# A change to a kernel

A Trainium2 kernel in raw Bass. Each change is traced through the code before it is run; then its result is given, and at the end why.

## The inputs

From the reference program:

~~~python
D_MODEL = 2048
BATCH = 1
SEQ = 256
DEPTH = 1
ML_HEADS = 8
ML_QK_DIM = D_MODEL // 2 // ML_HEADS
ML_V_DIM = D_MODEL // ML_HEADS
ML_QK_WIDTH = ML_HEADS * ML_QK_DIM
ML_WIDTH = ML_HEADS * ML_V_DIM
GATE_SOFTCAP = 15.0
DN_HEADS = 16
DN_HEAD_DIM = D_MODEL // DN_HEADS
DN_WIDTH = DN_HEADS * DN_HEAD_DIM
CONV_WIDTH = 4
CHUNK = 64
NORM_EPS = 1e-6
IN_SIZES = (ML_QK_WIDTH, ML_QK_WIDTH, ML_WIDTH, ML_WIDTH, ML_WIDTH, ML_HEADS, ML_HEADS,
            3 * DN_WIDTH, DN_WIDTH, DN_HEADS, DN_HEADS,
            D_MODEL, D_MODEL)
IN_DIM = sum(IN_SIZES)
OUT_DIM = ML_WIDTH + DN_WIDTH
GRID_W = 64
CTX_LEN = 256
MIX_WIDTH = D_MODEL
DA_HEADS = 8
DA_QK_DIM = 64
DA_V_DIM = 2 * DA_QK_DIM
DA_WIDTH = DA_HEADS * DA_V_DIM
NA_HEADS = 8
NA_HEAD_DIM = 128
NA_WIDTH = NA_HEADS * NA_HEAD_DIM
NA_WIN_ROWS = 8
NA_WIN_COLS = 16
Q_BLOCK = 128
ROPE_BASE = 10000.0
SUBLN_EPS = 1e-5
IN_COLS = 4 * DA_WIDTH + 4 * NA_WIDTH
NA_OFF = 4 * DA_WIDTH
_drawn_inputs = setup_inputs
def setup_inputs(seed=0):
    out = dict(first_inputs(seed))
    for name, value in second_inputs(seed + 1).items():
        if name != "x":
            out[name + "_2"] = value
    return out
def setup_inputs(seed=0):
    import zlib
    import numpy as np
    out = dict(_drawn_inputs(seed))
    spreads = {}
    factors = {'ml_i_bias': 8.0,
     'ml_norm_w': 8.0,
     'dn_norm_w': 4.661,
     'norm_g_2': 8.0,
     'b_mod_2': 4.325,
     'lam_q1_2': 64.0,
     'lam_k1_2': 64.0,
     'lam_q2_2': 6.157,
     'lam_k2_2': 5.509,
     'subln_g_2': 36.472,
     'rpb_2': 8.0,
     'final_g_2': 8.449}
    for name, (base, spread) in spreads.items():
        noise = np.random.default_rng([zlib.crc32(name.encode()), seed]).standard_normal(out[name].shape)
        drawn = base * np.exp(spread * noise) if base else spread * noise
        out[name] = __import__('jax').numpy.asarray(drawn.astype(out[name].dtype))
    for name, factor in factors.items():
        out[name] = (out[name] * factor).astype(out[name].dtype)
    return out
~~~

## The kernel

This version passes the check below. Parts that the changes do not touch are left out, as marked.

~~~python
from collections import namedtuple
from contextlib import ExitStack
import concourse.bass as bass
from concourse import mybir
F32 = mybir.dt.float32
F32R = mybir.dt.float32r
ALU = mybir.AluOpType
ACT = mybir.ActivationFunctionType
AX = mybir.AxisListType.X
T = 256
D = 2048
KT = D // 128
NEG = -1.0e30
KB = 1024
# ... lines 15 to 20 left out
        for kind in range(3):
# ... lines 22 to 41 left out
    for kind, col, mode in (("kaC", 1024, "ch"), ("vaC", 2048, "tok"), ("kbC", 5120, "ch"), ("vbC", 6144, "tok")):
        for m in range(2):
            t.append(Unit(kind, m, "w_in2", 0, col + 512 * m, mode, "u"))
    for kind, col, mode in (("kaX", 1024, "ch"), ("vaX", 2048, "tok"), ("qa", 0, "ch"), ("kbX", 5120, "ch"),
                            ("vbX", 6144, "tok"), ("qb", 4096, "ch"), ("sa", 3072, "tok"), ("sb", 7168, "tok")):
# ... lines 47 to 59 left out
def end(kind, n):
    return LAST[NUMBER[kind, n]]
class Steps:
    def __init__(self, sem, steps):
        self.sem, self.place, self.count = sem, {s: i for i, s in enumerate(steps)}, 0
        assert len(self.place) == len(steps)
    def at(self, step, k=0):
        return self.sem, k * len(self.place) + self.place[step] + 1
    def inc(self, step, k=0):
        self.count += 1
        assert self.at(step, k)[1] == self.count, (step, k, self.count)
        return self.sem, 1
# ... lines 72 to 78 left out
HA = (2, 3, 4, 5, 5, 6, 9, 9)
ML = (2, 6, 8, 10, 18, 25, 30)
H1 = (5, 6, 6, 6, 8, 8, 8, 10, 13, 17, 17, 18)
# ... lines 82 to 90 stand in the diff
        for k in range(count):
            plan[first + int(k / rate)].append(stage)
    def at(stage, first, slots):
        for k in slots:
            plan[first + k].append(stage)
# ... lines 96 to 99 left out
    for n in range(4):
        at(("mask", n), end("qkv", 3 * n + 2), MASK)
        at(("exp", n), end("qkv", 3 * n + 2), EXP)
        at(("quad", n), end("qkv", 3 * n + 2), QUAD if n < 3 else QUAD3)
    for k in range(12):
        at(("cv", k), end("qkv", k), CONVS if k % 3 < 2 else CONVS[:6])
    at("hb", end("dnz", 3), HB)
    for g in range(12):
        for i in range(8):
            steps("mod", 128 + 18 * g + 2 * i, 1)
        steps("mod", 128 + 18 * g + 17, 1)
    steps("mlrow", end("mlk", 0), 1)
# ... lines 112 to 118 stand in the diff
    for n in range(4):
        steps(("yae", n), end("ya", n), 5)
    at("h1", end("ya", 3), H1)
    at("hx", end("ya", 3), HX)
    for k, (kind, m) in enumerate((("kaX", 0), ("kaX", 1), ("qa", 0), ("qa", 1))):
        steps(("rope", k), end(kind, m) + 1, 1)
    at("atta", end("qa", 1), ATTA)
# ... lines 126 to 132 stand in the diff
    for name in PLAN[s]:
        if name in stages:
            next(stages[name], None)
def hybrid_program(nc, A, out):
    with ExitStack() as ctx:
        def sb(name, shape, dt=F32):
            return ctx.enter_context(nc.sbuf_tensor(name, shape, dt))
        def overlay(nbytes, *alts):
            got = {}
            for alt in alts:
                with ExitStack() as st:
                    used = 0
                    for name, shape, dt in alt:
                        got[name] = st.enter_context(nc.sbuf_tensor(name, shape, dt))
                        n = 4
                        for s in shape[1:]:
                            n *= s
                        used += n
                    assert used <= nbytes, (alt, used)
            ctx.enter_context(nc.sbuf_tensor("region_" + alts[0][0][0], [128, nbytes // 4], F32))
            return got
        def pad(n, k):
            return (n, [128, k * 256], F32)
        ident = sb("ident", [128, 128])
        ones = sb("ones", [128, 128])
# ... lines 158 to 172 left out
        modc = sb("modc", [128, 80])
# ... lines 174 to 190 left out
        U = overlay(32 * KB,
                    [("uH", [128, KT, T], F32R), ("uL", [128, KT, T], F32R)],
                    [("kTaX", [128, 8, T], F32), ("vaX", [128, 2, 1024], F32),
                     ("kTbX", [128, 8, T], F32), ("vbX", [128, 2, 1024], F32)],
                    [("oaH", [128, 8, T], F32R), ("oaL", [128, 8, T], F32R),
                     ("obH", [128, 8, T], F32R), ("obL", [128, 8, T], F32R)])
        R = overlay(80 * KB,
                    [("qk", [128, 8, T], F32), ("vv", [128, 4, T], F32),
                     ("yth", [128, 2, 4, T], F32),
                     ("E", [128, 4, 384], F32), ("PT", [128, 4, 384], F32), ("NT", [128, 4, 512], F32),
                     ("NB", [128, 32, 32], F32), ("X", [128, 8, 128], F32), ("XT", [128, 8, 128], F32),
                     ("XB", [128, 8, 32], F32), ("TB", [128, 8, 32], F32), ("Y6", [128, 8, 64], F32),
                     ("vt", [128, 2, 4, 128], F32),
                     ("sq0", [128, 4, T], F32), ("OB", [128, 2, D], F32)],
                    [pad("p8", 20), ("wsm", [128, KT, 48], F32), ("wsH", [128, KT, 128], F32R),
                     ("wsL", [128, KT, 128], F32R), ("rw", [128, 12, 256], F32)],
                    [pad("p9", 31), ("s_junk", [128, D], F32)],
                    [pad("p1", 64), ("xin", [128, 2, D], F32)],
# ... lines 209 to 215 stand in the diff
                    [pad("p4", 32), ("hres", [128, 2, D], F32),
                     ("tha", [128, 2, D], F32)],
                    [pad("p5", 32), ("OA", [128, 2, 1024], F32), ("qT2", [128, 8, T], F32),
                     ("kTaC", [128, 8, T], F32), ("vaC", [128, 2, 1024], F32),
                     ("kTbC", [128, 8, T], F32), ("vbC", [128, 2, 1024], F32)],
                    [pad("p6", 48), ("OB2", [128, 2, 1024], F32), ("SGb", [128, 2, 1024], F32),
                     ("xhat", [128, 2, D], F32)],
                    [("hfin", [128, 2, D], F32), ("res", [128, 2, D], F32), pad("p7", 32),
                     ("growb", [128, D], F32)])
        Z = overlay(16 * KB,
                    [("W1", [128, 4, 128], F32), ("U1", [128, 4, 128], F32), ("R2", [128, 4, 128], F32),
                     ("U2", [128, 4, 128], F32), ("NTd", [128, 8, 32], F32), ("sq1", [128, 4, T], F32)],
                    [("wm0", [128, 2, 512], F32), ("wm1", [128, 2, 512], F32), ("macc", [128, 2, 512], F32)],
                    [("cin", [128, 2, D], F32)],
# ... lines 230 to 236 stand in the diff
        qk, vv, yth, E, PT, NT, NB = (R[n] for n in ("qk", "vv", "yth", "E", "PT", "NT", "NB"))
        X, XT, XB, TB, Y6, vt, OB = (R[n] for n in ("X", "XT", "XB", "TB", "Y6", "vt", "OB"))
        squares = (R["sq0"], Z["sq1"])
        W1, U1, R2, U2, NTd = (Z[n][:, :, :] for n in ("W1", "U1", "R2", "U2", "NTd"))
        s_junk, wsm, wsH, wsL, rw, xin = (R[n] for n in ("s_junk", "wsm", "wsH", "wsL", "rw", "xin"))
        thb, yacc = R["thb"], R["yacc"]
        qT, kT, vml, hA, mth, mtmp, Em, PTm = (R[n] for n in ("qT", "kT", "vml", "hA", "mth", "mtmp", "Em", "PTm"))
        hres, tha = R["hres"], R["tha"]
        OA, qT2, kTaC, vaC, kTbC, vbC = (R[n] for n in ("OA", "qT2", "kTaC", "vaC", "kTbC", "vbC"))
        OB2, SGb, xhat = R["OB2"], R["SGb"], R["xhat"]
# ... lines 247 to 259 stand in the diff
        x_rows = A["x"].rearrange("b (t p) d -> p (b t) d", p=128)
        out_rows = out.rearrange("b (t p) d -> p (b t) d", p=128)
        rpb = A["rpb_by_offset"]
        mul, add, sub, mx, mn = ALU.mult, ALU.add, ALU.subtract, ALU.max, ALU.min
# ... lines 264 to 267 left out
        def four(bank):
            return bank[:, :].rearrange("p (h c) -> p h c", h=4)
        def half(bank, j):
            return bank[:, 256 * j:256 * j + 256]
        def sem(name):
            return ctx.enter_context(nc.semaphore(name))
        def steps(name, *names):
            return Steps(sem(name), names)
        x_in = [sem(f"x_in{n}") for n in range(4)]
        ident_in, vcol_in, rb_in, wsm_in = (sem(n + "_in") for n in ("ident", "vcol", "rb", "wsm"))
        mask_in, unit_in, perm_in, cos_in, sin_in, nmask_in, lam_in = (
            sem(n + "_in") for n in ("mask", "unit", "perm", "cos", "sin", "nmask", "lam"))
        raw_in = [sem(f"raw_in{b}") for b in range(NR)]
        wm_in = [sem(f"wm_in{b}") for b in range(2)]
        bias_in = [sem(f"bias_in{b}") for b in range(4)]
        cin_in, x2_in, fw_in, fg_in, h1_in = (sem(n + "_in") for n in ("cin", "x2", "fw", "fg", "h1"))
        spilled = [sem(f"spilled{i}") for i in range(2)]
        stored = [sem(f"stored{n}") for n in range(4)]
# ... lines 286 to 290 left out
        slot = steps("slot", "mm")
        tr_pe, tr_act, tr_dve = steps("tr_pe", "t"), steps("tr_act", "h"), steps("tr_dve", "k", "l")
        TU, THB, THA, TCTX, THX, TOA, TOB = 0, 8, 16, 24, 32, 40, 44
        def claim(e, bank, b, freed, *known):
            if bank[b] is not None and bank[b] not in known:
                e.wait_ge(*bank[b])
            bank[b] = freed
        def turn_pe(e, bank, base, src, pairs, *ready):
            for k in range(pairs):
                b = k % 4
                if k == 0:
                    for said in ready:
                        e.wait_ge(*said)
                claim(e, bank, b, tr_dve.at("l", base + k))
                for j in range(2):
                    for i in range(2):
                        t = e.transpose(SB[b][:, 256 * j + 128 * i:256 * j + 128 * i + 128],
                                        src[:, i, 128 * (2 * k + j):128 * (2 * k + j) + 128], ident[:, :])
                t.then_inc(*tr_pe.inc("t", base + k))
                yield
# ... lines 311 to 322 left out
        def turn_dve(e, base, H, L, pairs, scale, shift):
            for k in range(pairs):
                e.wait_ge(*tr_act.at("h", base + k))
                if shift:
                    if k:
                        e.wait_ge(*tr_dve.at("l", base + k - 1))
                    for j in range(2):
                        c = 2 * k + j
                        v = e.tensor_scalar(half(tsc, j), half(SB[k % 4], j), scale(c), shift(c), mul, add)
                    v.then_inc(*tr_dve.inc("k", base + k))
                    e.wait_ge(*tr_dve.at("k", base + k))
                    for j in range(2):
                        c = 2 * k + j
                        v = e.tensor_tensor(L[:, c, :], half(tsc, j), f32(H[:, c, :]), sub)
                    v.then_inc(*tr_dve.inc("l", base + k))
                else:
                    for j, name in enumerate(("k", "l")):
                        c = 2 * k + j
                        e.scalar_tensor_tensor(out=L[:, c, :], in0=half(SB[k % 4], j), scalar=scale(c),
                                               in1=f32(H[:, c, :]), op0=mul, op1=sub).then_inc(*tr_dve.inc(name, base + k))
                yield
# ... lines 344 to 350 left out
        rows_out = sem("rows_out")
# ... lines 352 to 381 left out
        def gates_act(e):
            e.wait_ge(wsm_in, 16)
            e.wait_ge(*zero.at("H"))
            for k in range(2):
                e.activation(spread(wsH, k), dense(wsm, k), ACT.Copy).then_inc(*g_act.inc(f"H{k}"))
# ... lines 387 to 391 left out
            e.activation(rw[BG, GB_, :], SB[0][BG, 0:256], ACT.Copy).then_inc(*g_act.inc("gb"))
            e.wait_ge(*g_act.at("t"))
            e.activation(rw[FG, IP, :], rw[IG, TT, :], ACT.Copy, scale=15.0).then_inc(*g_act.inc("ip"))
# ... lines 395 to 414 left out
        def gates_dve(e):
# ... lines 416 to 435 left out
            e.tensor_scalar(colBe[:, :, :], colBe[:, :, :], 1.0, None, add).then_inc(*g_dve.inc("b1"))
            e.wait_ge(*g_dve.at("b1"))
# ... lines 438 to 620 left out
        def conv_pe(e, bank, r):
            n, kind = divmod(r, 3)
            if kind < 2:
# ... lines 624 to 627 left out
                for b in range(2):
                    claim(e, bank, 2 + b, l2_act.at(f"ln{b}", m))
                    t = e.matmul(SB[2 + b][:, :], ones[:, :], squares[m % 2][:, 2 * b:2 * b + 2, :], start=True, stop=True,
                                 skip_group_check=True)
# ... lines 632 to 644 left out
        def quad_pe(e, bank, n):
# ... lines 646 to 652 left out
            for h in range(4):
# ... lines 654 to 659 left out
                e.matmul(SB[a + 1][:, 0:256], qk[:, 4 + h, 128:256], qk[:, h::4, 128:256], start=True, stop=True,
                         skip_group_check=True).then_inc(*qd_pe.inc(f"k{h}", n))
# ... lines 662 to 679 left out
            for m in range(8):
                c = slice(32 * m, 32 * m + 32)
                for B in range(2):
                    s = slice(64 * B + 32, 64 * B + 64)
                    p = e.matmul(SB[2 + B][64 * B:64 * B + 32, c], Y5[s, m, :], XT[s, m, s], start=True, stop=True,
                                 skip_group_check=True)
                p = e.matmul(SB[2][32:64, c], XT[32:64, m, 32:64], Y5[32:64, m, :], start=True, stop=True,
                             skip_group_check=True)
# ... lines 688 to 707 left out
            for h in range(4):
                m = e.matmul(SB[0][:, 128 * h:128 * h + 128], XT[:, 2 * h, :], vt[:, 0, h, :], start=True, stop=True,
                             skip_group_check=True)
# ... lines 711 to 714 left out
            for h in range(4):
                m = e.matmul(SB[1][:, 128 * h:128 * h + 128], NT[:, h, 128:256], W1[:, h, :], start=True, stop=True,
                             skip_group_check=True)
            m.then_inc(*qd_pe.inc("r", n))
            yield
            e.wait_ge(*qd_dve.at("R", n))
            claim(e, bank, 2, qd_dve.at("U2", n))
            for h in range(4):
                m = e.matmul(SB[2][:, 128 * h:128 * h + 128], XT[:, 2 * h + 1, :], R2[:, h, :], start=True, stop=True,
                             skip_group_check=True)
            m.then_inc(*qd_pe.inc("u", n))
            claim(e, bank, 3, qd_dve.at("o0", n))
            for h in range(4):
                m = e.matmul(SB[3][:, 128 * h:128 * h + 128], PT[:, h, 0:128], U1[:, h, :], start=True, stop=True,
                             skip_group_check=True)
# ... lines 730 to 748 left out
        def quad_act(e, n):
            for i in range(2):
                e.wait_ge(*qd_pe.at(f"tv{i}", n))
                if i == 0 and n:
                    e.wait_ge(*qd_dve.at("R", n - 1))
                e.activation(vt[:, i], SB[1 + i][:, :], ACT.Copy).then_inc(*qd_act.inc(f"vt{i}", n))
# ... lines 755 to 757 left out
            e.wait_ge(*qd_dve.at("p3", n))
# ... lines 759 to 783 left out
            e.activation(Y6[64:128, :, :], SB[0][64:128, :], ACT.Copy).then_inc(*qd_act.inc("y6", n))
# ... lines 785 to 792 left out
            e.activation(W1, four(SB[0]), ACT.Copy).then_inc(*qd_act.inc("W", n))
# ... lines 794 to 809 left out
        def quad_dve(e, n):
# ... lines 811 to 855 left out
            e.tensor_tensor(U1, four(SB[0]), be[0], mul).then_inc(*qd_dve.inc("U", n))
            yield
            e.wait_ge(*qd_pe.at("r", n))
            e.tensor_tensor(R2, four(SB[1]), vt[:, 1], add).then_inc(*qd_dve.inc("R", n))
            yield
            e.wait_ge(*qd_pe.at("u", n))
            e.tensor_tensor(U2[:, :, :], four(SB[2]), be[1], mul).then_inc(*qd_dve.inc("U2", n))
# ... lines 863 to 869 left out
        def decays_pool(e, n):
            e.dma_start(E[:, :, 0:256], rowGd[4 * n:4 * n + 4, :].partition_broadcast(128)).then_inc(rowG_in, 16)
# ... lines 872 to 881 left out
        def quad_pool(e, n):
# ... lines 883 to 903 left out
            if n < 3:
                e.wait_ge(*qd_dve.at("p3", n))
# ... lines 906 to 908 left out
        def dnz_act(e, n, banks):
            if n:
                e.wait_ge(*dz_dve.at("b1", n - 1))
# ... lines 912 to 915 left out
        def dnz_dve(e, n, banks):
            e.wait_ge(*qd_dve.at("o1", n))
            if n:
                e.wait_ge(*dz_dve.at("b1", n - 1))
# ... lines 920 to 929 left out
        def gate_b_act(e, n, banks):
# ... lines 931 to 934 left out
            for i in range(2):
                e.activation(thb[:, i, :], banks[i][:, :], ACT.Tanh, scale=0.5).then_inc(*gb_act.inc(f"t{i}", n))
        def out_b_dve(e, n, banks):
            e.wait_ge(*gb_act.at("t1", n))
            for i in range(2):
# ... lines 940 to 945 stand in the diff
        mv_pe, mv_act, mv_dve = steps("mv_pe", "o"), steps("mv_act", "q0", "q1"), steps("mv_dve", "d0", "d1")
# ... lines 947 to 958 stand in the diff
                    e.wait_ge(*ml_act.at("c", 4 * hf + 3))
                    e.wait_ge(*ml_dve.at("c", 4 * hf + 3))
# ... lines 961 to 976 stand in the diff
                    h = 4 * hf + k
                    claim(e, bank, 0, mq_dve.at("p", h), mq_dve.at("p", h - 1) if k else None)
                    e.matmul(SB[0][:, 0:256], kT[:, h, 0:128], qT[:, h, :], start=True, stop=True, skip_group_check=True)
                    e.matmul(SB[0][:, 256:384], kT[:, h, 128:256], qT[:, h, 128:256], start=True, stop=True,
                             skip_group_check=True).then_inc(*mq_pe.inc("s", h))
                yield
        def maxima_pool(e, h):
# ... lines 984 to 989 stand in the diff
        def mlstm_pool(e, hf):
            for k in range(5):
# ... lines 992 to 1083 left out
        def ml_z_dve(e, n, banks):
            q = MG.index(("mlz", n))
            if n:
                e.wait_ge(*mz_dve.at("b1", n - 1))
# ... lines 1088 to 1119 left out
        def lambda_pe(e, bank):
# ... lines 1121 to 1125 left out
            e.matmul(SB[0][:, 0:1], ones[0:1, :], lamt[:, 5:6], start=True, stop=True,
                     skip_group_check=True).then_inc(*lam_pe.inc("b"))
# ... lines 1128 to 1131 left out
        mod_dve = steps("mod_dve", *[f"{g}.{s}" for g in range(12) for s in
# ... lines 1133 to 1153 left out
        def modulate_dve(e):
            e.wait_ge(*cond_dve.at("s"))
            for g in range(12):
                for i in range(8):
# ... lines 1158 to 1161 left out
                    for k in range(2):
                        for v in range(heads_of(g)):
# ... lines 1164 to 1167 left out
                            else:
                                e.wait_ge(*mod_dve.at(f"{g}.{i}{0}{v}" if k else f"{g}.{i - 1}{1}{v}"))
                                w = e.scalar_tensor_tensor(out=a, in0=src, scalar=s, in1=a, op0=mul, op1=add)
                            w.then_inc(*mod_dve.inc(f"{g}.{i}{k}{v}"))
                    yield
                e.wait_ge(*mod_pe.at("s", g))
                for v in range(heads_of(g)):
                    c = (0, 48)[v] + 4 * g
                    e.tensor_tensor(modc[:, c:c + 4], SB[0][:, 4 * v:4 * v + 4], vcol[:, BM + 4 * g:BM + 4 * g + 4],
                                    add).then_inc(*mod_dve.inc(f"{g}.c{v}"))
# ... lines 1178 to 1199 left out
        def context_pool(e):
            e.wait_ge(*mod_dve.at("11.c0"))
# ... lines 1202 to 1205 left out
            e.dma_start(fw[:, :], A["final_norm_w"].partition_broadcast(128)).then_inc(fw_in, 16)
            yield
        def context_act(e):
# ... lines 1209 to 1218 left out
            e.activation(st[:, 32:34], st[:, 32:34], ACT.Ln, scale=1.0 / D, bias=eps[:, 0:1]).then_inc(*cx_act.inc("ln"))
# ... lines 1220 to 1246 left out
        ga_act = steps("ga_act", "t0", "t1")
# ... lines 1248 to 1375 left out
        def rope_pe(e, bank, k):
# ... lines 1377 to 1381 left out
            for b in range(2):
                claim(e, bank, b, rp_dve.at(f"s{b}", k))
                e.matmul(SB[b][:, :], perm[:, :], kc_part(kind, m, b), start=True, stop=True,
                         skip_group_check=True).then_inc(*rp_pe.inc(f"p{b}", k))
# ... lines 1386 to 1412 left out
        def attend_a_pe(e, bank):
            for n in range(18):
# ... lines 1415 to 1423 left out
                if n >= 2:
# ... lines 1425 to 1427 left out
                    for q in range(4):
                        v = (vaX, vaC)[q // 2][:, q % 2, 128 * h:128 * h + 128]
                        m = e.matmul(SB[3][:, 0:128], aT[:, n % 2, 128 * q:128 * q + 128], v, start=q == 0, stop=q == 3,
                                     skip_group_check=True)
                    m.then_inc(*aa_pe.inc(f"v{n - 2}"))
                if n < 16:
                    h, i = ITEMS[n]
                    for j in range(2):
                        claim(e, bank, j, aa_act.at(f"e{j}.{n}"))
                        for c in range(2):
                            m = e.matmul(half(SB[j], c), qT2[64 * j:64 * j + 64, h, 128 * i:128 * i + 128],
                                         (kTaX, kTaC)[c][64 * j:64 * j + 64, h, :], start=True, stop=True,
                                         skip_group_check=True)
                    m.then_inc(*aa_pe.inc(f"s{n}"))
                yield
        def attend_a_act(e):
            for n in range(18):
                if 1 <= n <= 16:
                    e.wait_ge(*aa_pe.at(f"t{n - 1}"))
                    e.activation(aT[:, (n - 1) % 2, :], SB[2][:, :], ACT.Copy).then_inc(*aa_act.inc(f"aT{n - 1}"))
# ... lines 1448 to 1464 left out
        def attend_a_dve(e):
            e.wait_ge(*lam_dve.at("c"))
            for n in range(18):
                if n >= 2:
                    h, i = ITEMS[n - 2]
                    e.wait_ge(*aa_act.at(f"q{n - 2}"))
                    e.tensor_copy(OA[:, i, 128 * h:128 * h + 128], SB[3][:, 0:128]).then_inc(*aa_dve.inc(f"o{n - 2}"))
                if n < 16:
# ... lines 1473 to 1476 left out
                    e.wait_ge(*aa_dve.at(f"m1.{n}"))
# ... lines 1478 to 1494 left out
        ab_pe = steps("ab_pe", *attention_names(16, ("s",), ("t",), ("v",)))
# ... lines 1496 to 1513 left out
        def attend_b_pe(e, bank):
            for n in range(18):
                if n == 0:
                    e.wait_ge(*kc_act.at("c", KC["qb", 1]))
                    e.wait_ge(*kc_dve.at("c", KC["qb", 1]))
                if 1 <= n <= 16:
# ... lines 1520 to 1524 left out
                    m.then_inc(*ab_pe.inc(f"t{n - 1}"))
                if n >= 2:
# ... lines 1527 to 1529 left out
                    for q in range(4):
                        v = (vbX, vbC)[q // 2][:, q % 2, 128 * h:128 * h + 128]
                        m = e.matmul(SB[3][:, 0:128], aT[:, n % 2, 128 * q:128 * q + 128], v, start=q == 0, stop=q == 3,
                                     skip_group_check=True)
                    m.then_inc(*ab_pe.inc(f"v{n - 2}"))
                if n < 16:
# ... lines 1536 to 1540 left out
                    m.then_inc(*ab_pe.inc(f"s{n}"))
                yield
        def attend_b_act(e):
            for n in range(18):
                if 1 <= n <= 16:
                    e.wait_ge(*ab_pe.at(f"t{n - 1}"))
                    e.activation(aT[:, (n - 1) % 2, :], SB[2][:, :], ACT.Copy).then_inc(*ab_act.inc(f"aT{n - 1}"))
                if n >= 2:
                    h, i = ITEMS[n - 2]
                    e.wait_ge(*ab_pe.at(f"v{n - 2}"))
# ... lines 1551 to 1559 left out
        def attend_b_dve(e):
            e.wait_ge(nmask_in, 16)
            for n in range(18):
                if n < 16:
# ... lines 1564 to 1569 left out
                    e.wait_ge(*ab_pe.at(f"s{n}"))
# ... lines 1571 to 1580 left out
        sa_dve, sb_dve = steps("sa_dve", "a0", "a1", "b0", "b1"), steps("sb_dve", "a0", "a1")
        ob_dve = steps("ob_dve", "x0", "x1")
        def silu_a_act(e, n, banks):
            if n:
                e.wait_ge(*sa_dve.at("b1", n - 1))
# ... lines 1586 to 1589 left out
        def silu_a_dve(e, n, banks):
            e.wait_ge(*(sa_dve.at("b1", n - 1) if n else aa_dve.at("n1")))
            for i in range(2):
                e.wait_ge(*sg_act.at(f"t{i}", n))
                e.scalar_tensor_tensor(out=SGb[:, i, 512:1024], in0=SGb[:, i, 0:512], scalar=1.0, in1=banks[i][:, :],
                                       op0=add, op1=mul).then_inc(*sa_dve.inc(f"a{i}", n))
            for i in range(2):
                s = OA[:, i, 512 * n:512 * n + 512]
                e.wait_ge(*sa_dve.at(f"a{i}", n))
                e.scalar_tensor_tensor(out=s, in0=SGb[:, i, 512:1024], scalar=0.5 * 0.8, in1=s, op0=mul,
                                       op1=mul).then_inc(*sa_dve.inc(f"b{i}", n))
        def silu_b_act(e, n, banks):
            if n == 0:
                e.wait_ge(*sa_dve.at("b1", 1))
# ... lines 1604 to 1612 left out
        def silu_b_pool(e):
            e.wait_ge(*slot.at("mm", end("sb", 1)))
# ... lines 1615 to 1617 left out
        def sub_col(c):
            return col(SUB)
        def one_col(c):
            return ones[:, 0:1]
        def gated_b_dve(e):
            e.wait_ge(*ab_act.at("o15"))
            e.wait_ge(*sb_dve.at("a1", 1))
            for i in range(2):
                e.scalar_tensor_tensor(out=OB2[:, i, :], in0=SGb[:, i, :], scalar=0.5, in1=OB2[:, i, :], op0=mul,
                                       op1=mul).then_inc(*ob_dve.inc(f"x{i}"))
            yield
            yield from turn_dve(e, TOB, obH, obL, 4, one_col, None)
# ... lines 1630 to 1632 left out
        def gated_b_pe(e, bank):
            yield
            yield from turn_pe(e, bank, TOB, OB2, 4, ob_dve.at("x1"))
        def gated_b_pool(e):
# ... lines 1637 to 1663 stand in the diff
        fin_dve = steps("fin_dve", "ss", "var", "inv", "w2", "wv", "w3", "rstd", "y0", "y1")
        def out_act(e, n, banks):
            s = slice(512 * n, 512 * n + 512)
            if n == 3:
                e.activation(st[:, 62:63], eps[:, 0:1], ACT.Sqrt).then_inc(*fin_act.inc("warm"))
            for i in range(2):
# ... lines 1670 to 1684 stand in the diff
                out_scale_dve(e, n)
        def out_scale_dve(e, n):
            s = slice(512 * n, 512 * n + 512)
            for i in range(2):
                e.wait_ge(*of_act.at(f"q{i}", n))
                e.tensor_tensor(res[:, i, s], res[:, i, s], fg[:, s], mul).then_inc(*fm_dve.inc(f"m{i}", n))
        def last_act(e):
# ... lines 1692 to 1694 left out
            e.wait_ge(*fm_dve.at("m1", 3))
            for j in range(2):
                r = res[:, 0, 1024 * j:1024 * j + 1024]
                e.activation(r, r, ACT.Copy, scale=st[:, 60:61]).then_inc(*fin_act.inc(f"y{j}"))
                e.wait_ge(*fin_act.at(f"y{j}"))
                e.dma_start(out_rows[:, 0, 1024 * j:1024 * j + 1024], r).then_inc(stored[j], 16)
        def last_dve(e):
# ... lines 1702 to 1705 left out
            e.tensor_scalar(rs[:, 0:2], st[:, 60:62], 1.0 / D, 1e-6, mul, add).then_inc(*fin_dve.inc("var"))
# ... lines 1707 to 1712 left out
        def split_act(e, s):
# ... lines 1714 to 1716 left out
            e.activation(WH[s % NH][:, :, :], raw[s % NR][:, :, :], ACT.Copy).then_inc(*wh.inc("WH", s))
# ... lines 1718 to 1747 left out
        def product_pe(e, s):
# ... lines 1749 to 1758 left out
            for k in range(2):
                H, L, c = moving(unit, 2 * i + k)
                for n, (x, w) in enumerate(((H, WH[h]), (L, WH[h]), (H, WL[h]))):
                    first, last = i == 0 and k == 0 and n == 0, i == 7 and k == 1 and n == 2
                    if unit.mode == "tok":
                        for j in range(2):
                            m = e.matmul(banks[j][:, :], x[:, c, 128 * j:128 * j + 128], w[:, k, :], start=first, stop=last,
                                         skip_group_check=True)
# ... lines 1767 to 1826 left out
        def _(e):
# ... lines 1828 to 1839 left out
            for j in range(2):
                e.wait_ge(*fin_dve.at(f"y{j}"))
                e.dma_start(out_rows[:, 1, 1024 * j:1024 * j + 1024],
                            res[:, 1, 1024 * j:1024 * j + 1024]).then_inc(stored[2 + j], 16)
# ... lines 1844 to 1846 left out
        def _(e):
            e.dma_start(ident[:, :], A["c_ident"]).then_inc(ident_in, 16)
# ... lines 1849 to 1853 left out
            stages = {"u": turn_act(e, TU, uH, 8, lambda c: col(NW + c), None), "gates": gates_act(e),
# ... lines 1855 to 1859 left out
                      "oa": turn_act(e, TOA, oaH, 4, sub_col, None), "ob": gated_b_act(e)}
# ... lines 1861 to 1875 left out
        def _(e):
            e.memset(ones[:, :], 1.0).then_inc(*init.inc("ones"))
# ... lines 1878 to 1882 left out
            stages = {"u": turn_dve(e, TU, uH, uL, 8, lambda c: col(NW + c), None), "gates": gates_dve(e),
                      "cond": condition_dve(e), "hb": turn_dve(e, THB, hH, hL, 8, lambda c: col(DNW), None),
                      "ha": turn_dve(e, THA, hH, hL, 8, lambda c: col(MLW + c), None), "lam": lambda_dve(e),
# ... lines 1886 to 1892 stand in the diff
            stages.update({("yae", n): out_a_dve(e, n) for n in range(4)})
            stages.update({("rope", k): rope_dve(e, k) for k in range(4)})
            take_turns(stages, -1)
# ... lines 1896 to 1902 left out
        def _(e):
# ... lines 1904 to 1907 left out
                                    (sinT[:, :], "c_sin", sin_in), (nmask[:, :], "c_nmask", nmask_in),
                                    (lamr[:, :, :], "c_lam", lam_in)):
                e.dma_start(dst, A[name]).then_inc(done, 16)
# ... lines 1911 to 1917 stand in the diff
            stages.update({("quad", n): quad_pool(e, n) for n in range(4)})
            stages.update({("mask", n): exponents_pool(e, n) for n in range(4)})
            take_turns(stages, -1)
            for s in range(NS):
                if s == end("ga", 0):
                    gate_a_pool(e)
                if s == end("sb", 1):
# ... lines 1925 to 1927 left out
        def _(e):
            bank = [None] * 4
            e.wait_ge(ident_in, 16)
            stages = {"u": turn_pe(e, bank, TU, xin, 8, nx_dve.at("x0"), nx_act.at("x1")), "gates": gates_pe(e, bank),
                      "hb": turn_pe(e, bank, THB, OB, 8, dz_dve.at("b1", 3)),
                      "ha": turn_pe(e, bank, THA, hA, 8, mz_dve.at("b1", 3)), "lam": lambda_pe(e, bank),
# ... lines 1934 to 1941 stand in the diff
            stages.update({("rope", k): rope_pe(e, bank, k) for k in range(4)})
            take_turns(stages, -1)
# ... lines 1944 to 1946 left out
def _constants(np):
    f = np.float32
    ident = np.eye(128, dtype=f)
# ... lines 1950 to 1963 left out
    c0 = np.clip(j - 8, 0, 48)[:, None]
    k = np.arange(64)[None, :]
    nmask = np.where((k >= c0) & (k < c0 + 16), f(0), f(NEG)).astype(f)
    return dict(c_ident=ident, c_mask0=mask0, c_unit=unit, c_perm=perm, c_cos=cosT, c_sin=sinT, c_nmask=nmask)
# ... lines 1968 to 2001 left out
~~~

## The check

Each version is built for the chip and then run in the instruction-level simulator with its race detector on. The run must end, and the outputs must be finite and agree with the reference within bounds. A version can fail by a data race, a semaphore race, a deadlock, NaN or inf, wrong values, a read of memory that it has not written, or a refusal by the build. The simulator fills memory that was never written with NaN and refuses most reads of bytes that still belong to an earlier tile.

## Change 1, to the kernel above

~~~diff
--- before.py
+++ after.py
@@ -82,9 +82,9 @@
 HX = (24, 26, 27, 29, 34, 36, 39, 41, 51)
 ATTA = (2, 4, 7, 10, 12, 14, 16, 18, 20, 22, 25, 30, 32, 34, 36, 39, 41, 43, 47)
 ATTB = (1, 2, 5, 6, 7, 8, 11, 14, 15, 16, 19, 20, 22, 25, 27, 29, 30, 33)
+LAM = (10, 12, 15, 19)
 OA_ = (2, 5, 9, 12)
 OB_ = (0, 2, 3, 4, 5)
-ROW = (7, 8, 9, 11)
 def timetable():
     plan = {s: [] for s in range(-1, NS)}
     def steps(stage, first, count, rate=1.0):
@@ -112,7 +112,7 @@
     for half in range(2):
         at(("ml", half), end("mlv", 2 * half + 1), ML)
     at("ha", end("mlz", 3), HA)
-    steps("lam", end("mlz", 3) + 10, 4)
+    at("lam", end("mlz", 3), LAM)
     steps("ctx", end("ga", 3), 1)
     steps("ctx", end("ga", 3) + 6, 3)
     steps("ctx", end("ga", 3) + 9, 9)
@@ -126,7 +126,7 @@
     at("attb", end("qb", 1), ATTB)
     at("oa", end("sa", 1), OA_)
     at("ob", end("sb", 1), OB_)
-    at("row", end("sb", 1), ROW)
+    at("row", 0, (end("ga", 3) + 2, end("qb", 1) + 30))
     return plan
 PLAN = timetable()
 def take_turns(stages, s):
@@ -209,7 +209,7 @@
                     [("hH", [128, KT, T], F32R), ("hL", [128, KT, T], F32R), pad("p2", 16),
                      ("thb", [128, 2, 512], F32), ("tmp", [128, 2, 512], F32), pad("p3", 8),
                      ("yacc", [128, 2, D], F32)],
-                    [("qT", [128, 8, T], F32), ("kT", [128, 8, T], F32), ("vml", [128, 2, D], F32),
+                    [("qT", [128, 8, T], F32), ("kT", [128, 8, T], F32), ("vml", [128, 2, 8, 257], F32),
                      ("hA", [128, 2, D], F32),
                      ("mth", [128, 2, 512], F32), ("mtmp", [128, 2, 512], F32),
                      ("Em", [128, 2, 384], F32), ("PTm", [128, 2, 384], F32)],
@@ -230,7 +230,7 @@
                     [("fw", [128, D], F32)],
                     [("E1", [128, 512], F32), ("E2", [128, 512], F32), ("att", [128, 2, 512], F32),
                      ("aT", [128, 2, 512], F32), ("bias", [128, 4, 256], F32)],
-                    [("fg", [128, D], F32), ("gmat", [128, 2, 128], F32)])
+                    [("fg", [128, D], F32)])
         uH, uL, hH, hL = U["uH"], U["uL"], R["hH"], R["hL"]
         oaH, oaL, obH, obL = (U[n] for n in ("oaH", "oaL", "obH", "obL"))
         kTaX, vaX, kTbX, vbX = (U[n] for n in ("kTaX", "vaX", "kTbX", "vbX"))
@@ -247,13 +247,14 @@
         hfin, res, growb = R["hfin"], R["res"], R["growb"]
         wmr, macc, cin, fw = (Z["wm0"], Z["wm1"]), Z["macc"], Z["cin"], Z["fw"]
         E1, E2, att, aT, bias = (Z[n] for n in ("E1", "E2", "att", "aT", "bias"))
-        fg, gmat = Z["fg"], Z["gmat"]
+        fg = Z["fg"]
         zth = yth[:, 0, :, :].rearrange("p (a b) t -> p a (b t)", a=2)
         ztmp = yth[:, 1, :, :].rearrange("p (a b) t -> p a (b t)", a=2)
         GB = [ctx.enter_context(nc.psum_tensor(f"GB{i}", [128, 512], F32)) for i in range(4)]
         SB = [ctx.enter_context(nc.psum_tensor(f"SB{i}", [128, 512], F32)) for i in range(4)]
         h1d = nc.dram_tensor("h1_spill", [128, 2, D], F32).ap()
         rowGd = nc.dram_tensor("decay_rows", [16, 256], F32).ap()
+        growd = nc.dram_tensor("gate_row", [D], F32).ap()
         rowMd = nc.dram_tensor("maximum_rows", [8, 256], F32).ap()
         weights = {n: A[k].rearrange("a (kt p) c -> p (a kt) c", p=128) for n, k in (
             ("w_in", "w_in"), ("w_out", "w_out"), ("w_in2", "w_in_2"), ("w_out2", "w_out_2"), ("w_mod", "w_mod_2"))}
@@ -940,6 +941,7 @@
                 e.scalar_tensor_tensor(out=yacc[:, i, 512 * n:512 * n + 512], in0=thb[:, i, :], scalar=1.0,
                                        in1=banks[i][:, :], op0=add, op1=mul).then_inc(*yb_dve.inc(f"y{i}", n))
         ml_act, ml_dve = steps("ml_act", "c"), steps("ml_dve", "c")
+        ones_pool = steps("ones_pool", "v")
         ML = {(kind, m): k for k, (kind, m) in enumerate(
             (u.kind, u.n) for u in UNITS if u.kind in ("mlq", "mlk", "mlv"))}
         mq_pe, mq_act, mq_dve = steps("mq_pe", "s"), steps("mq_act", "x"), steps("mq_dve", "ea", "e", "p")
@@ -947,12 +949,14 @@
         mn_act, mn_dve = steps("mn_act", "ln", "rs"), steps("mn_dve", "ab", "mx", "inv", "s1", "s2", "x", "h0", "h1")
         def ml_to(kind, m, j):
             if kind == "mlv":
-                return vml[:, j, 512 * m:512 * m + 512]
+                return vml[:, j, 2 * m:2 * m + 2, 0:256]
             return (qT if kind == "mlq" else kT)[:, 4 * m + 2 * j:4 * m + 2 * j + 2, :]
         def ml_copy_act(e, kind, m, banks):
-            e.activation(ml_to(kind, m, 0), banks[0][:, :], ACT.Copy).then_inc(*ml_act.inc("c", ML[kind, m]))
+            e.activation(ml_to(kind, m, 0), banks[0][:, :].rearrange("p (h c) -> p h c", h=2),
+                         ACT.Copy).then_inc(*ml_act.inc("c", ML[kind, m]))
         def ml_copy_dve(e, kind, m, banks):
-            e.tensor_copy(ml_to(kind, m, 1), banks[1][:, :]).then_inc(*ml_dve.inc("c", ML[kind, m]))
+            e.tensor_copy(ml_to(kind, m, 1), banks[1][:, :].rearrange("p (h c) -> p h c", h=2),
+                          ).then_inc(*ml_dve.inc("c", ML[kind, m]))
         def ml_pe(e, bank, hf):
             for k in range(5):
                 if k == 0:
@@ -961,16 +965,15 @@
                 if k:
                     h = 4 * hf + k - 1
                     p = PTm[:, h % 2]
-                    v = [vml[:, i, 256 * h:256 * h + 256] for i in range(2)]
+                    v = [vml[:, i, h, :] for i in range(2)]
+                    if h == 0:
+                        e.wait_ge(*ones_pool.at("v"))
                     e.wait_ge(*mq_dve.at("p", h))
                     claim(e, bank, 2, mv_dve.at("d0", h))
                     claim(e, bank, 3, mv_dve.at("d1", h))
-                    for o, l, r, a, b in ((SB[2][:, 0:256], p[:, 0:128], v[0], True, True),
-                                          (SB[2][:, 256:257], p[:, 0:128], ones[:, 0:1], True, True),
-                                          (SB[3][:, 0:256], p[:, 128:256], v[0], True, False),
-                                          (SB[3][:, 0:256], p[:, 256:384], v[1], False, True),
-                                          (SB[3][:, 256:257], p[:, 128:256], ones[:, 0:1], True, False),
-                                          (SB[3][:, 256:257], p[:, 256:384], ones[:, 0:1], False, True)):
+                    for o, l, r, a, b in ((SB[2][:, 0:257], p[:, 0:128], v[0], True, True),
+                                          (SB[3][:, 0:257], p[:, 128:256], v[0], True, False),
+                                          (SB[3][:, 0:257], p[:, 256:384], v[1], False, True)):
                         m = e.matmul(o, l, r, start=a, stop=b, skip_group_check=True)
                     m.then_inc(*mv_pe.inc("o", h))
                 if k < 4:
@@ -984,6 +987,7 @@
             e.dma_start(Em[:, h % 2, 0:256], rowMd[h:h + 1, :].partition_broadcast(128)).then_inc(rowM_in[h % 2], 16)
         def first_maxima_pool(e):
             e.wait_ge(*yb_dve.at("y1", 3))
+            e.memset(vml[:, :, :, 256:257], 1.0).then_inc(*ones_pool.inc("v"))
             for h in range(2):
                 maxima_pool(e, h)
             yield
@@ -1637,27 +1641,15 @@
             e.wait_ge(*ab_act.at("o15"))
             e.dma_start(fg[:, :], A["final_g_2"].partition_broadcast(128)).then_inc(fg_in, 16)
             yield
-        rw_pe = steps("rw_pe", "g")
-        rw_dve = steps("rw_dve", "m0", "m1", "m2", "m3", "c")
-        def row_pe(e, bank):
-            for b in range(4):
-                claim(e, bank, b, rw_dve.at("c", b))
-                for q in range(4):
-                    e.wait_ge(*rw_dve.at(f"m{q}", b))
-                    e.matmul(SB[b][:, 128 * q:128 * q + 128], gmat[:, q % 2, :], ident[:, :], start=True, stop=True,
-                             skip_group_check=True).then_inc(*rw_pe.inc("g", 4 * b + q))
-                yield
-        def row_dve(e):
-            for b in range(4):
-                for q in range(4):
-                    c = 4 * b + q
-                    if c >= 2:
-                        e.wait_ge(*rw_pe.at("g", c - 2))
-                    e.tensor_scalar(gmat[:, c % 2, :], ones[:, :], modc[:, 32 + c:33 + c], None,
-                                    mul).then_inc(*rw_dve.inc(f"m{q}", b))
-                e.wait_ge(*rw_pe.at("g", 4 * b + 3))
-                e.tensor_copy(growb[:, 512 * b:512 * b + 512], SB[b][:, :]).then_inc(*rw_dve.inc("c", b))
-                yield
+        row_out, row_in = sem("row_out"), sem("row_in")
+        def row_pool(e):
+            e.wait_ge(*mod_dve.at("11.c0"))
+            e.dma_start(growd.rearrange("(p c) -> p c", p=128), modc[:, 32:48]).then_inc(row_out, 16)
+            yield
+            e.wait_ge(row_out, 16)
+            e.wait_ge(*ab_pe.at("s15"))
+            e.dma_start(growb[:, :], growd.partition_broadcast(128)).then_inc(row_in, 16)
+            yield
         of_act, of_dve = steps("of_act", "q0", "q1"), steps("of_dve", "a0", "b0", "a1", "b1")
         fm_dve = steps("fm_dve", "m0", "m1")
         fin_act = steps("fin_act", "warm", "sqrt", "y0", "y1")
@@ -1670,15 +1662,17 @@
                 e.wait_ge(*of_dve.at(f"b{i}", n))
                 e.activation(hres[:, i, s], res[:, i, s], ACT.Square,
                              accum_out=st[:, 52 + 4 * i + n:53 + 4 * i + n]).then_inc(*of_act.inc(f"q{i}", n))
+        grow = growb[:, :].rearrange("q (p c) -> q c p", c=16)
         def out_dve(e, n, banks):
             s = slice(512 * n, 512 * n + 512)
             if n == 0:
-                e.wait_ge(*rw_dve.at("c", 3))
+                e.wait_ge(row_in, 16)
                 e.wait_ge(h1_in, 16)
                 e.wait_ge(fg_in, 16)
             e.wait_ge(*slot.at("mm", end("out", n)))
             for i in range(2):
-                e.tensor_tensor(res[:, i, s], banks[i][:, :], growb[:, s], mul).then_inc(*of_dve.inc(f"a{i}", n))
+                e.tensor_tensor(res[:, i, s].rearrange("p (c k) -> p c k", c=4), four(banks[i]), grow[:, 4 * n:4 * n + 4, :],
+                                mul).then_inc(*of_dve.inc(f"a{i}", n))
                 e.wait_ge(*of_dve.at(f"a{i}", n))
                 e.tensor_tensor(res[:, i, s], res[:, i, s], hfin[:, i, s], add).then_inc(*of_dve.inc(f"b{i}", n))
             if n < 3:
@@ -1886,7 +1880,7 @@
                       "mod": modulate_dve(e), "ctx": context_dve(e), "h1": h1_norm_dve(e),
                       "hx": turn_dve(e, THX, hH, hL, 8, sc1_col, shift_col),
                       "atta": attend_a_dve(e), "attb": attend_b_dve(e),
-                      "oa": turn_dve(e, TOA, oaH, oaL, 4, sub_col, None), "ob": gated_b_dve(e), "row": row_dve(e)}
+                      "oa": turn_dve(e, TOA, oaH, oaL, 4, sub_col, None), "ob": gated_b_dve(e)}
             stages.update({("cv", r): conv_dve(e, r) for r in range(12)})
             stages.update({("quad", n): quad_dve(e, n) for n in range(4)})
             stages.update({("ml", hf): mlstm_dve(e, hf) for hf in range(2)})
@@ -1911,7 +1905,7 @@
             e.wait_ge(*nx_act.at("s3"))
             e.memset(f32(wsL[:, :, :]), 0.0).then_inc(*zero.inc("L"))
             stages = {"mod": modulate_pool(e), "ctx": context_pool(e), "h1": h1_spill_pool(e), "attb": attend_b_pool(e),
-                      "ob": gated_b_pool(e), "mlrow": first_maxima_pool(e)}
+                      "ob": gated_b_pool(e), "mlrow": first_maxima_pool(e), "row": row_pool(e)}
             stages["gates"] = gates_pool(e)
             stages.update({("cv", r): conv_pool(e, r) for r in range(12)})
             stages.update({("ml", hf): mlstm_pool(e, hf) for hf in range(2)})
@@ -1934,8 +1928,7 @@
                       "mod": modulate_pe(e, bank), "ctx": context_pe(e, bank),
                       "hx": turn_pe(e, bank, THX, xhat, 8, h1_dve.at("x1")),
                       "atta": attend_a_pe(e, bank), "attb": attend_b_pe(e, bank),
-                      "oa": turn_pe(e, bank, TOA, OA, 4, sa_dve.at("b1", 1)), "ob": gated_b_pe(e, bank),
-                      "row": row_pe(e, bank)}
+                      "oa": turn_pe(e, bank, TOA, OA, 4, sa_dve.at("b1", 1)), "ob": gated_b_pe(e, bank)}
             stages.update({("cv", r): conv_pe(e, bank, r) for r in range(12)})
             stages.update({("quad", n): quad_pe(e, bank, n) for n in range(4)})
             stages.update({("ml", hf): ml_pe(e, bank, hf) for hf in range(2)})
~~~

### Trace

1. The diff, hunk by hunk.
 - `LAM` spreads the four lambda slots to +10, 12, 15, 19. `ROW` goes, and "row" gets two slots at `end("ga",3)+2` and `end("qb",1)+30`.
 - `vml` becomes [128,2,8,257].
 - `gmat` goes. DRAM `growd` [2048] arrives.
 - The ml copies get 3-D views. `ml_pe` has three matmuls of 257 columns in place of six.
 - `first_maxima_pool` sets column 256 to 1.0 and increments `ones_pool`.
 - `row_pe` and `row_dve` go. `row_pool` arrives with `row_out` and `row_in`.
 - `out_dve` reads the view `grow`. The stage dictionaries follow.

2. Does the region still fit? `vml` grows from 16384 to 2·8·257·4 = 16448 bytes. The sum is 8192+8192+16448+16384+4096+4096+3072+3072 = 63552, below 81920. `yacc`, at 65536, stays clear of `PTm`, which ends at 63552.

3. The 64 extra bytes move what follows.
 - `vml` is 16384..32832 and `hA` 32832..49216.
 - `mth` is 49216..53312, `mtmp` ..57408, `Em` ..60480, `PTm` ..63552.
 - In the same region `hH`/`hL` are 0..32768, `thb` 49152..53248, `tmp` 53248..57344, `hres` 32768..49152, `tha` 49152..65536.

4. Does "ha" damage its own source? `turn_act` and `turn_dve` write `hH`/`hL` only up to 32768, and `hA` begins at 32832. The layout closes this.

5. Can the tail of `hA` meet `tha`? `hA[:,1,2032:2048]` now occupies 49152..49216, the bytes of `tha[:,0,0:16]`. Formerly the two only touched. The tail is read by pair k=7 of `turn_pe`, at `end("mlz",3)+9` by `HA`. A gate writer running at the end of unit `ga` 0 could come near that slot. The lines of the `ga` activation (within 1248 to 1375), the ACT loop and the unit order are left out, so whether that write waits for the transposes is not printed. This stays an open risk, neither closed nor a finding.

6. Does the memset hit live bytes? `e.wait_ge(*yb_dve.at("y1", 3))` stands before it. The last `yb` product must have completed for its banks to be read, so `hL` is no longer being read. Bytes 32768..32832 once held the head of `NT`. The last reader of `NT` as a whole is the PE in the quads, and `dnz_dve` waits `qd_dve.at("o1", n)` before the later units. The operand is SBUF on GpSimd, which is legal, and columns 0:256 are disjoint from column 256.

7. Are the ones seen before use? `ml_pe` waits `ones_pool.at("v")`, value 1, at h=0. Later heads follow on the same PE queue. The increment is in "mlrow" at `end("mlk",0)`, ahead of the maxima DMAs that the heads already needed, so this wait adds no new cycle in the printed lines.

8. Values and banks in `ml_pe`.
 - For h=0, `vml[:,0,0,:]` is 257 contiguous words. For h=7 it is `vml[:,i,7,:]`.
 - The output `SB[2][:, 0:257]` is 1028 bytes, inside one 2 KiB bank.
 - SB[3] takes start on v[0] and accumulates v[1] over the same 257 columns. The Trainium skill's PSUM page says a first matmul clears the bank's written bits and a later one adds where they are set. Column 256 therefore holds both row sums, as before.
 - `mv_pe` "o" still sits on the last matmul.

9. Copies. For mlv m=3, j=1 the output is `vml[:,1,6:8,0:256]` and the input bank is viewed [128,2,256], so the shapes agree. `qT[:, 4m+2j:4m+2j+2, :]` is also [128,2,256]. The bank's tokens stay on partitions, and 512 columns are exactly heads 2m and 2m+1.

10. Is the gate complete when sent? `modc` columns 32..47 are written at g=8..11, v=0. `row_pool` waits `mod_dve.at("11.c0")`, which follows all of them on one counted semaphore. That g ends at step 128+198+17 = 343, and `context_pool` waits the same value.

11. DRAM order. `growd` is read only after `e.wait_ge(row_out, 16)`. The DMA page says the full 16 means all data landed, so neither NaN nor a stale row is left there.

12. Who owns `growb`? Its bytes 65536..73728 are `kTbC` (32K+8+8+8+8). `ab_pe.at("s15")` covers the last score matmul; the printed `attend_b_pe` uses only `vbX`/`vbC` afterwards, and `vbC` begins at 73728. `xhat` and `yacc` share these bytes but were used earlier; the PE read of `xhat` precedes s15 on a queue whose matmuls complete in program order.

13. Could Pool block itself? `ATTB[15]` is 29 and row's second slot is +30, so PE reaches s15 first in the timetable. "attb" is placed before "row" in the same list. The bias loader's lines are left out; by its slots most of its loads are already issued. No cycle shows.

14. Does the permutation come out right? growd[16p+c] = modc[p,32+c], the gate of feature 128c+p. `grow` maps growb[q,16p+c] to [q,c,p]. For n=0 it takes c=0..3, for n=3 c=12..15, giving features 128c+p. `four(banks[i])` and the view of `res` are both [128,4,128]. There is one PSUM input, and both SBUF operands start at partition 0.

15. Removed waits. `rw_dve.at("c",3)` guarded `growb`; `row_in` at 16 replaces it, with a single DMA on that semaphore. `gmat` and the SB claims leave together. `fg` keeps `ab_act.at("o15")`.

16. `LAM` is applied through one shared `PLAN`, so all engines keep one order. Claims guard SB[0] across the longer gaps. The last slot, +19, is well before "atta", whose DVE waits `lam_dve.at("c")`.

17. Weighing. The printed lines order the ones column, the row round trip and the reuse of `kTbC`, and the values match. The riskiest new row access is the broadcast into `growb`, closed by `e.wait_ge(*ab_pe.at("s15"))`. The main doubt is the 64-byte meeting of `hA` and `tha`, which would be a data race if the unseen gate write is not ordered after pair 7. With no printed line showing that fault, the forecast is a pass with real doubt.

Verdict before the run: it passes the check (chance of passing: 60 in 100).

### Result

The version failed with a data race.

~~~text
RaceCondition: Single-core race (core 0)
READ(hA) without proper synchronization with prior op WRITE(tha) which is Activation instruction #690, but this READ is only synchronized with Activation instructions through #685.
Prior Instruction I-2849 : ACT Activation wait:S[slot]>=328 out=[dt.float32@tha_set:[[4096, 128], [1, 512]]] in=[dt.float32@GB0_set:[[512, 128], [1, 512]], 0, 0.5, 0] func=ActivationFunctionType.Tanh  update:S[ga_act]++1
Current Instruction I-15415 :  PE Matmult out=[dt.float32@SB3_set+384:[[512, 128], [1, 128]]] in=[dt.float32@ident_set:[[128, 128], [1, 128]], dt.float32@hA_set+3968:[[4096, 128], [1, 128]]] start_tensor_calc=True stop_tensor_calc=True is_transpose=True tile_size=(128, 128) tile_position=(0, 0)  update:S[tr_pe]++1
~~~

## Trying a fix

Step 5 named it. The PE transpose reads `hA` elements 3968..4095, whose last 16 occupy 49152..49216; Tanh #690 writes `tha` from 49152, while that read's waits cover ACT only through #685. The 257-wide `vml` caused the shift; the repair must return `hA` to 32768..49152.

~~~diff
--- before.py
+++ after.py
@@ -210,8 +210,9 @@
                      ("thb", [128, 2, 512], F32), ("tmp", [128, 2, 512], F32), pad("p3", 8),
                      ("yacc", [128, 2, D], F32)],
-                    [("qT", [128, 8, T], F32), ("kT", [128, 8, T], F32), ("vml", [128, 2, 8, 257], F32),
+                    [("qT", [128, 8, T], F32), ("vml", [128, 2, 8, 257], F32),
+                     ("Em", [128, 2, 384], F32), ("PTm", [128, 2, 384], F32), ("p0", [128, 496], F32),
                      ("hA", [128, 2, D], F32),
                      ("mth", [128, 2, 512], F32), ("mtmp", [128, 2, 512], F32),
-                     ("Em", [128, 2, 384], F32), ("PTm", [128, 2, 384], F32)],
+                     ("kT", [128, 8, T], F32)],
                     [pad("p4", 32), ("hres", [128, 2, D], F32),
                      ("tha", [128, 2, D], F32)],
~~~

`qT`, `vml`, `Em`, `PTm` and 1984 spare bytes fill 0..32768. `hA`, `mth` and `mtmp` regain their former places, and `kT` ends at 65536, where `yacc` begins. `hH`/`hL` writes over `Em` and `PTm` follow the PE's last head, and the `tha` write over `kT` follows the score matmuls. The new risks are left-out readers of the moved bytes and a later fault in the row round trip. Chance of passing: 80 in 100.

The patched version passed the check.

The pass shows that the simulated run meets no race, wrong value or build refusal; the patched version was not run on a chip. The patch cures the fault and keeps the whole change, at the price of 1984 idle bytes. The cause's "must return" is too strong: `tha` could move, or the Tanh wait. `hH` ends at 16384, so only `hL` overlies `Em` and `PTm`. The orders named over moved bytes rest partly on left-out lines.

## Why change 1 failed

A read must be ordered with a prior write of the same bytes; the message states this rule. Before the change `hA` ended exactly where `tha` began, so no order was needed. `turn_pe` waits for `hA`'s producer and its bank, not for the gate write.

The Trainium skill's overview calls unsynced access to the same memory a real hazard. A Tanh landing first would put gate values into sixteen features that the transpose reads.

The trace in hindsight. Step 5 reached the exact bytes, the exact pair (k=7) and the gate writer, then left it "neither closed nor a finding", and step 17 weighed that as a pass. It allowed for an order between accesses which had needed none, because their bytes had been disjoint.

The printed code favoured the fault. `tha` also lies on `mth`, so a gate write must come after the last use of `mth`, likely the mlz products (those lines are left out). The transposes start from `mz_dve.at("b1", 3)`, which marks the end of those products. Two successors of one event are not ordered with each other by it, and `HA` delays the last pair to slot 9. A Tanh wait on pair 7 would have been needed only after this change.

Step 2 compared the sum with the region and checked `yacc`. That says nothing of the other alternatives, of which step 3 listed only some ranges. The remaining byte sums and the gate permutation recount correctly, and the pass of the patched version agrees with them.

To carry over. When a buffer in an overlaid region grows, recompute the byte ranges of that buffer and of every later one in its alternative against all the other alternatives. Treat a pair that was disjoint and now overlaps as unordered until a wait, a chain of waits or another order is found, even for 64 bytes.
